# A change to a kernel

A Trainium2 kernel in Tile for eight cores. Each change is traced through the code before it is run; then its result is given, and at the end why.

## The inputs

From the reference program:

~~~python
D_MODEL = 1024
BATCH = 1
SEQ = 1024
DEPTH = 1
GRID_W = 64
CTX_LEN = 256
D_SSD = D_MODEL
SSD_HEADDIM = 64
SSD_HEADS = D_SSD // SSD_HEADDIM
SSD_GROUPS = 4
SSD_HEADS_PER_GROUP = SSD_HEADS // SSD_GROUPS
SSD_STATE = 128
CONV_W = 5
CHUNK = 128
CONV_DIM = D_SSD + 2 * SSD_GROUPS * SSD_STATE
D_FOURIER = D_MODEL // 2
FOURIER_GROUPS = 4
FOURIER_CH = D_FOURIER // FOURIER_GROUPS
D_MIX = D_SSD + D_FOURIER
D_PROJ = D_SSD + CONV_DIM + 2 * SSD_HEADS + D_FOURIER
N_EXPERT_GROUPS = 4
EXPERTS_PER_GROUP = 8
N_EXPERTS = N_EXPERT_GROUPS * EXPERTS_PER_GROUP
TOP_K_INNER = 2
D_EXPERT = D_MODEL // 2
EXPERT_BLOCK = 128
EPS = 1e-6
kernel_name = 'hybrid_ssd_fourier_hmoe_dit_block'
_drawn_inputs = setup_float32
def setup_float32(seed: int = 0) -> dict:
    key = jax.random.key(0)
    ks = jax.random.split(key, 26)
    f32 = jnp.float32
    def nrm(k, shape, scale):
        return jax.random.normal(k, shape, f32) * scale
    def gain(k, shape):
        return 1.0 + 0.05 * jax.random.normal(k, shape, f32)
    dt0 = jnp.exp(jax.random.uniform(ks[10], (DEPTH, 2, SSD_HEADS), f32,
                                     math.log(1e-3), math.log(1e-1)))
    dt_bias = dt0 + jnp.log(-jnp.expm1(-dt0))
    a_log = jnp.log(jax.random.uniform(ks[11], (DEPTH, 2, SSD_HEADS), f32, 1.0, 16.0))
    return {
        'x': nrm(ks[0], (BATCH, SEQ, D_MODEL), 1.0),
        'c': nrm(ks[1], (BATCH, D_MODEL), 1.0),
        'ctx': nrm(ks[2], (BATCH, CTX_LEN, D_MODEL), 1.0),
        'c_ctx': nrm(ks[3], (D_MODEL,), 1.0),
        'w_mod': nrm(ks[4], (DEPTH, D_MODEL, 6 * D_MODEL), D_MODEL ** -0.5),
        'b_mod': nrm(ks[5], (DEPTH, 6 * D_MODEL), 0.02),
        'norm1': gain(ks[6], (DEPTH, D_MODEL)),
        'w_in': nrm(ks[7], (DEPTH, D_MODEL, D_PROJ), D_MODEL ** -0.5),
        'conv_w': nrm(ks[8], (DEPTH, CONV_W, CONV_DIM), CONV_W ** -0.5),
        'conv_b': nrm(ks[9], (DEPTH, CONV_DIM), 0.02),
        'dt_bias': dt_bias,
        'a_log': a_log,
        'd_skip': gain(ks[12], (DEPTH, SSD_HEADS)),
        'ssd_norm': gain(ks[13], (DEPTH, D_SSD)),
        'w_four': nrm(ks[14], (DEPTH, FOURIER_GROUPS, FOURIER_CH, FOURIER_CH), FOURIER_CH ** -0.5),
        'w_out': nrm(ks[15], (DEPTH, D_MIX, D_MODEL), D_MIX ** -0.5),
        'norm2': gain(ks[16], (DEPTH, D_MODEL)),
        'w_rg': nrm(ks[17], (DEPTH, D_MODEL, N_EXPERT_GROUPS), D_MODEL ** -0.5),
        'b_rg': nrm(ks[18], (DEPTH, N_EXPERT_GROUPS), 0.01),
        'w_re': nrm(ks[19], (DEPTH, N_EXPERT_GROUPS, D_MODEL, EXPERTS_PER_GROUP), D_MODEL ** -0.5),
        'b_re': nrm(ks[20], (DEPTH, N_EXPERT_GROUPS, EXPERTS_PER_GROUP), 0.01),
        'w_eg': nrm(ks[21], (DEPTH, N_EXPERTS, D_MODEL, D_EXPERT), D_MODEL ** -0.5),
        'w_eu': nrm(ks[22], (DEPTH, N_EXPERTS, D_MODEL, D_EXPERT), D_MODEL ** -0.5),
        'w_ed': nrm(ks[23], (DEPTH, N_EXPERTS, D_EXPERT, D_MODEL), D_EXPERT ** -0.5),
        'final_norm': gain(ks[24], (D_MODEL,)),
    }
def setup_float32(seed=0):
    import zlib
    import numpy as np
    out = dict(_drawn_inputs(seed))
    spreads = {}
    factors = {'d_skip': 5.047, 'b_rg': 3.161, 'b_re': 3.959}
    for name, (base, spread) in spreads.items():
        noise = np.random.default_rng([zlib.crc32(name.encode()), seed]).standard_normal(out[name].shape)
        drawn = base * np.exp(spread * noise) if base else spread * noise
        out[name] = jnp.asarray(drawn.astype(out[name].dtype))
    for name, factor in factors.items():
        out[name] = (out[name] * factor).astype(out[name].dtype)
    return out
def setup_inputs():
    return {k: jnp.asarray(v).astype(jnp.bfloat16) for k, v in setup_float32(0).items()}
~~~

## The kernel

This version passes the check below. Parts that the changes do not touch are left out, as marked.

~~~python
import numpy as np
import ml_dtypes
import concourse.bass as bass
from concourse import mybir
BF = mybir.dt.bfloat16
F32 = mybir.dt.float32
I32 = mybir.dt.int32
AF = mybir.ActivationFunctionType
OP = mybir.AluOpType
GROUPS = [list(range(8))]
EPS = 1e-6
def input_shard_spec():
    return {}
def _dbg(tc, name, ap):
    pass
def _consts(nc):
    bf = ml_dtypes.bfloat16
    i = np.arange(128)
    c = {}
    c["ident"] = np.eye(128)
    c["mle"] = (i[:, None] <= i[None, :]) * 1.0
    c["mge"] = (i[:, None] >= i[None, :]) * 1.0
# ... lines 23 to 36 left out
    dft = np.stack([np.cos(a2), np.sin(a2)], axis=1)
    dft = dft.reshape(8, 128, 2, 512).transpose(1, 0, 2, 3).reshape(128, 8 * 2 * 512).astype(bf)
# ... lines 39 to 46 left out
_ORDER = ["ident", "mle", "mge", "mgt", "mlt", "ones", "iota", "cosc", "sinc", "alt"]
def kernel(tc, ins, outs):
    nc = tc.nc
    pid = nc.partition_id()
    g2 = pid // 2
    small_d, dft_d, vals_d, idf_d = _consts(nc)
    out = outs[0]
    V, S, T, G, SY = nc.vector, nc.scalar, nc.tensor, nc.gpsimd, nc.sync
    x_d = ins["x"][0, :, :]
    ctx_d = ins["ctx"][0, :, :]
    wmod_d = ins["w_mod"][0, :, :].rearrange("(p k) c -> p k c", k=8)
    win_d = ins["w_in"][0, :, :].rearrange("(k p) c -> p k c", p=128)
    bmod_d = ins["b_mod"]
    H2D = nc.dram_tensor("h2_all", [1024, 1024], BF)
    YD = [nc.dram_tensor("y_part%d" % i, [1152, 512], BF) for i in range(2)]
    from contextlib import ExitStack
    es = ExitStack()
    pp = es.enter_context(tc.tile_pool(name="pp", bufs=1))
    ps = es.enter_context(tc.psum_pool(name="ps", bufs=8))
    def bank(dtype=F32, n=None, name="bank"):
        if n is None:
            n = 512 if dtype == F32 else 1024
        return ps.tile([128, n], dtype, tag="bank", name=name)
    X = mybir.AxisListType.X
    cst = pp.tile([128, 128 * len(_ORDER)], BF, name="cst")
    C = {k: cst[:, 128 * n:128 * (n + 1)] for n, k in enumerate(_ORDER)}
    rows = pp.tile([128, 8, 512], F32, name="rows")
    yT_all = pp.tile([128, 8, 128], BF, name="yT_all")
    fT_all = pp.tile([128, 9, 128], BF, name="fT_all")
    xm = pp.tile([128, 1024], BF, name="xm")
    wr = pp.tile([128, 8, 36], BF, name="wr")
    wr32 = pp.tile([128, 8, 36], F32, name="wr32")
    brow = pp.tile([128, 36], BF, name="brow")
    fnrow = pp.tile([128, 1024], BF, name="fnrow")
    vals = pp.tile([128, 8, 4, 4], BF, name="vals")
    idf = pp.tile([128, 128], F32, name="idf")
    KINDS = (("w_eg", 8), ("w_eu", 8), ("w_ed", 4))
    def wtiles(pool):
        return {kind: pool.tile([128, a, 4096 // a], BF, tag=kind, name=kind) for kind, a in KINDS}
    def wload(w, kind, e, eng=None):
        sv = ins[kind][0, :, :, :].rearrange("e (k p) f -> e p k f", p=128)
        (eng or SY).dma_start(out=w, in_=sv[bass.ds(e, 1), :, :, :].rearrange("e p k f -> (e p) k f"))
    def wload3(w, e):
        for kind, _ in KINDS:
            wload(w[kind][:], kind, e)
    pwA = es.enter_context(tc.tile_pool(name="pwA", bufs=1))
    pwo = es.enter_context(tc.tile_pool(name="pwo", bufs=1))
    wout = pwo.tile([128, 8, 1024], BF, tag="big", name="wout")
    woutf = pwo.tile([128, 4, 1024], BF, tag="small", name="woutf")
    pa = ExitStack()
    p1 = pa.enter_context(tc.tile_pool(name="p1", bufs=1))
    hh = ExitStack()
    ph = hh.enter_context(tc.tile_pool(name="ph", bufs=1, side="right"))
    pe = ExitStack()
    pe1 = pe.enter_context(tc.tile_pool(name="pe1", bufs=1))
    sqs = [pe1.tile([128, 1024], BF, name="sq%d" % i) for i in range(2)]
    cc = pe1.tile([128, 8, 2], BF, name="cc")
    SY.dma_start(out=cc[:, :, 0], in_=ins["c"][0, :].rearrange("(p k) -> p k", k=8))
    S.dma_start(out=cc[:, :, 1], in_=ins["c_ctx"][:].rearrange("(p k) -> p k", k=8))
    wmA = pe1.tile([128, 8, 256], BF, name="wmA")
    SY.dma_start(out=wmA[:], in_=wmod_d[:, :, bass.ds(pid * 256, 256)])
    bA = pe1.tile([128, 2], BF, name="bA")
    S.dma_start(out=bA[:], in_=bmod_d[0, bass.ds(pid * 256, 256)].rearrange("(c p) -> p c", p=128))
    S.dma_start(out=cst[:], in_=small_d[:, :])
    n1 = pe1.tile([128, 8], BF, name="n1")
    S.dma_start(out=n1[:], in_=ins["norm1"][0, :].rearrange("(k p) -> p k", p=128))
    wc = ph.tile([128, 8, 512], BF, name="wc")
    wt = ph.tile([128, 8, 132], BF, name="wt")
    wf = pe1.tile([128, 8, 128], BF, name="wf")
    wcol = [pid * 128 + 1024, g2 * 128 + 2048, g2 * 128 + 2560, pid * 128]
    def wcload(j):
        SY.dma_start(out=wc[:, :, 128 * j:128 * (j + 1)], in_=win_d[:, :, bass.ds(wcol[j], 128)])
    xr = []
    for t in range(10):
        a = pe1.tile([128, 1024], BF, name="xr%d" % t)
        src = x_d[128 * t:128 * (t + 1), :] if t < 8 else ctx_d[128 * (t - 8):128 * (t - 7), :]
        SY.dma_start(out=a[:], in_=src)
        xr.append(a)
        if t == 7:
            wcload(0)
    SY.dma_start(out=wf[:], in_=win_d[:, :, bass.ds(g2 * 128 + 3104, 128)])
    wcload(1)
    for d in range(2):
        SY.dma_start(out=wt[:, :, 128 + 2 * d:130 + 2 * d], in_=win_d[:, :, bass.ds(pid * 2 + 3072 + 16 * d, 2)])
    wcload(2)
    wcload(3)
    w4 = p1.tile([128, 64], BF, name="w4")
    G.dma_start(out=w4[:], in_=ins["w_four"][0, :, :, :].rearrange("g c d -> (g c) d")[bass.ds(g2 * 128, 128), bass.ds((pid % 2) * 64, 64)])
    cw = p1.tile([128, 5, 3], BF, name="cw")
    cb_ = p1.tile([128, 3], BF, name="cb_")
    choff = [pid * 128, g2 * 128 + 1024, g2 * 128 + 1536]
    for j in range(2):
        G.dma_start(out=cw[:, :, j], in_=ins["conv_w"][0, :, bass.ds(choff[j], 128)].rearrange("k p -> p k"))
        G.dma_start(out=cb_[:, j:j + 1], in_=ins["conv_b"][0, bass.ds(choff[j], 128)].rearrange("(p o) -> p o", o=1))
    sf = pe1.tile([128, 8, 2], F32, name="sf")
    sc_ = p1.tile([128, 8, 2, 2], BF, name="sc_")
# ... lines 143 to 145 left out
    mA = pe1.tile([128, 2, 2], F32, name="mA")
# ... lines 147 to 152 left out
    modA = pe1.tile([128, 8, 4], F32, name="modA")
    with tc.collective(replica_groups=GROUPS, shared_outs=[modA[:]], sems=1) as cl:
        inc = cl.remote_dma_broadcast_einops(modA[:], mA[:].rearrange("p c v -> p (c v)"), remote_sem=cl.sems[0], repeat="R p f -> S p R f")
        cl.wait_inc(cl.sems[0], inc, acquire=[modA[:]])
    alog = p1.tile([128, 2, 2], BF, name="alog")
    dtb = p1.tile([128, 2, 2], BF, name="dtb")
    G.dma_start(out=dtb[:], in_=ins["dt_bias"][0:1, :, bass.ds(pid * 2, 2)].partition_broadcast(128).rearrange("p o d h -> p (o d) h"))
    G.dma_start(out=alog[:], in_=ins["a_log"][0:1, :, bass.ds(pid * 2, 2)].partition_broadcast(128).rearrange("p o d h -> p (o d) h"))
    j = 2
    G.dma_start(out=cw[:, :, j], in_=ins["conv_w"][0, :, bass.ds(choff[j], 128)].rearrange("k p -> p k"))
    G.dma_start(out=cb_[:, j:j + 1], in_=ins["conv_b"][0, bass.ds(choff[j], 128)].rearrange("(p o) -> p o", o=1))
    dsk = p1.tile([128, 1], BF, name="dsk")
    for h in range(2):
        G.dma_start(out=dsk[64 * h:64 * (h + 1), :], in_=ins["d_skip"][0:1, bass.ds(pid * 2 + h, 1)].partition_broadcast(64).rearrange("p o d -> p (o d)"))
    snw = p1.tile([128, 8], BF, name="snw")
    n2row = p1.tile([128, 1024], BF, name="n2row")
    zero = p1.tile([128, 512], BF, name="zero")
    G.memset(zero[:], 0.0)
    G.dma_start(out=snw[:], in_=ins["ssd_norm"][0, :].rearrange("(k p) -> p k", p=128))
    G.dma_start(out=xm[:], in_=x_d[bass.ds(pid * 128, 128), :])
    G.dma_start(out=n2row[:], in_=ins["norm2"][0:1, :].partition_broadcast(128).rearrange("p o d -> p (o d)"))
    G.dma_start(out=fnrow[:], in_=ins["final_norm"][:].unsqueeze(0).partition_broadcast(128).rearrange("p o d -> p (o d)"))
    G.dma_start(out=wr[:, :, 0:4], in_=ins["w_rg"][0, :, :].rearrange("(p k) e -> p k e", k=8))
    for g in range(4):
        G.dma_start(out=wr[:, :, 4 + 8 * g:12 + 8 * g], in_=ins["w_re"][0, g, :, :].rearrange("(p k) e -> p k e", k=8))
    G.dma_start(out=brow[:, 0:4], in_=ins["b_rg"][0:1, :].partition_broadcast(128).rearrange("p o d -> p (o d)"))
    G.dma_start(out=brow[:, 4:36], in_=ins["b_re"][0:1, :, :].partition_broadcast(128).rearrange("p o g e -> p (o g e)"))
    G.dma_start(out=vals[:], in_=vals_d[:, :].rearrange("p (r g v) -> p r g v", r=8, g=4))
    G.dma_start(out=idf[:], in_=idf_d[:, :])
    wmB = ph.tile([128, 8, 512], BF, name="wmB")
    SY.dma_start(out=wmB[:], in_=wmod_d[:, :, bass.ds(pid * 512 + 2048, 512)])
    bBr = ph.tile([128, 512], BF, name="bBr")
    SY.dma_start(out=bBr[:], in_=bmod_d[0:1, bass.ds(pid * 512 + 2048, 512)].partition_broadcast(128).rearrange("p o d -> p (o d)"))
    s1 = pe1.tile([128, 2, 8], F32, name="s1")
    b1 = pe1.tile([128, 2, 8], F32, name="b1")
    hT = ph.tile([128, 8, 1280], BF, name="hT")
    ev = 0
    for n0, n in ((0, 4), (4, 4), (8, 2)):
        ss = pe1.tile([128, 4], F32, name="ss%d" % n0)
        for i in range(n):
            t = n0 + i
            sq = sqs[t % 2]
            if t % 2 == 0:
                S.activation(sq[:], xr[t][:], AF.Square, accum_out=ss[:, i:i + 1])
            else:
                V.scalar_tensor_tensor(sq[:], xr[t][:], 1.0, xr[t][:], OP.mult, OP.mult, accum_out=ss[:, i:i + 1])
        V.tensor_scalar(ss[:, 0:n], ss[:, 0:n], 1.0 / 1024, EPS, OP.mult, OP.add)
        S.activation(ss[:, 0:n], ss[:, 0:n], AF.Ln)
        S.activation(ss[:, 0:n], ss[:, 0:n], AF.Exp, scale=-0.5)
        for i in range(n):
            V.tensor_scalar(xr[n0 + i][:], xr[n0 + i][:], ss[:, i:i + 1], None, OP.mult)
        if n0 == 0:
            mv = modA[:].rearrange("p r (c v) -> p r c v", v=2)
            for v in range(2):
                V.scalar_tensor_tensor(s1[:, v, :].rearrange("p (r c) -> p r c", c=2), mv[:, 4:8, :, v], 1.0, n1[:].rearrange("p (r c) -> p r c", c=2), OP.add, OP.mult)
                V.tensor_copy(b1[:, v, :].rearrange("p (r c) -> p r c", c=2), mv[:, 0:4, :, v])
        v = 0 if n0 < 8 else 1
        for k in range(8):
            b = bank(BF)
            for i in range(n):
                T.transpose(b[:, 128 * i:128 * (i + 1)], xr[n0 + i][:, 128 * k:128 * (k + 1)], C["ident"])
            dst = hT[:, k, 128 * n0:128 * (n0 + n)]
            if ev % 2 == 0:
                S.activation(dst, b[:, 0:128 * n], AF.Identity, scale=s1[:, v, k:k + 1], bias=b1[:, v, k:k + 1])
            else:
                V.tensor_scalar(dst, b[:, 0:128 * n], s1[:, v, k:k + 1], b1[:, v, k:k + 1], OP.mult, OP.add)
            ev += 1
    ab = p1.tile([128, 128], BF, name="ab")
    b = bank()
    T.matmul(b[:, 0:64], lhsT=C["cosc"], rhs=w4[:], start=True, stop=True)
    b2 = bank()
    T.matmul(b2[:, 0:64], lhsT=C["sinc"], rhs=w4[:], start=True, stop=True)
    V.tensor_copy(ab[:, 0:64], b[:, 0:64])
    V.tensor_copy(ab[:, 64:128], b2[:, 0:64])
    wfT = pe1.tile([128, 8, 128], BF, name="wfT")
    b = bank(BF)
    for k in range(8):
        T.transpose(b[:, 128 * k:128 * (k + 1)], wf[:, k, :], C["ident"])
    V.tensor_copy(wfT[:], b[:].rearrange("p (k q) -> p k q", k=8))
    for hf in range(2):
        b = bank()
        for k in range(4):
            T.matmul(b[:, 128 * k:128 * (k + 1)], lhsT=wfT[:, 4 * hf + k, :], rhs=ab[:], start=True, stop=True)
        V.tensor_copy(wt[:, 4 * hf:4 * hf + 4, 0:128], b[:].rearrange("p (k q) -> p k q", k=4))
    dg = p1.tile([128, 3, 5, 128], BF, name="dg")
    cwf = p1.tile([128, 5, 3], F32, name="cwf")
    cbf = p1.tile([128, 3], F32, name="cbf")
    def taps(j):
        V.tensor_copy(cwf[:, :, j], cw[:, :, j])
        V.tensor_copy(cbf[:, j:j + 1], cb_[:, j:j + 1])
        for k in range(5):
            V.tensor_scalar(dg[:, j, k, :], C["ident"], cwf[:, k, j:j + 1], None, OP.mult)
    pe.close()
    pl = ExitStack()
    l1 = pl.enter_context(tc.tile_pool(name="l1", bufs=1, reuse_waits="tile"))
    l2 = pl.enter_context(tc.tile_pool(name="l2", bufs=2, reuse_waits="tile"))
    dft = l1.tile([128, 8, 2, 512], BF, name="dft")
    for a in range(2):
        SY.dma_start(out=dft[:, :, a, :], in_=dft_d[:, :].rearrange("p (k t l) -> p k t l", k=8, t=2)[:, :, a, :])
    W = [wtiles(pwA)]
    SY.dma_start(out=wout[:], in_=ins["w_out"][0, 0:1024, :].rearrange("(k p) c -> p k c", p=128))
    SY.dma_start(out=woutf[:], in_=ins["w_out"][0, 1024:1536, :].rearrange("(k p) c -> p k c", p=128))
    wload3(W[0], pid)
    for i in range(2):
        for j in range(2):
            SY.dma_start(out=YD[i][512 * j:512 * (j + 1), :].rearrange("(p a) c -> p a c", p=128), in_=zero[:].unsqueeze(1).to_broadcast([128, 4, 512]))
    xab = p1.tile([128, 8, 128], BF, name="xab")
    dtr = p1.tile([128, 10, 4], F32, name="dtr")
    ul = ph.tile([128, 3, 1028], BF, name="ul")
    uc = ph.tile([128, 2, 260], BF, name="uc")
    for j in range(3):
        V.memset(ul[:, j, 0:2], 0.0)
        V.memset(ul[:, j, 1026:1028], 0.0)
    V.memset(uc[:, :, 0:2], 0.0)
    V.memset(uc[:, :, 258:260], 0.0)
    zs = p1.tile([128, 1024], BF, name="zs")
    xl = l1.tile([128, 3, 1280], BF, name="xl")
    def proj(j, hf):
        b = bank()
        o, n = (512 * hf, 512) if hf < 2 else (1024, 256)
        for k in range(8):
            T.matmul(b[:, 0:n], lhsT=wc[:, k, 128 * j:128 * (j + 1)], rhs=hT[:, k, o:o + n], start=(k == 0), stop=(k == 7))
        return b
    def proj_u(j, hf):
        b = proj(j, hf)
        if hf < 2:
            V.tensor_copy(ul[:, j, 2 + 512 * hf:2 + 512 * (hf + 1)], b[:])
        else:
            V.tensor_copy(uc[:, j, 2:258], b[:, 0:256])
    def conv(j, hf):
        b = bank()
        o, n = (512 * hf, 512) if hf < 2 else (1024, 256)
        for k in range(5):
            src = ul[:, j, 512 * hf + k:512 * hf + k + 512] if hf < 2 else uc[:, j, k:k + 256]
            T.matmul(b[:, 0:n], lhsT=dg[:, j, k, :], rhs=src, start=(k == 0), stop=(k == 4))
        S.activation(xl[:, j, o:o + n], b[:, 0:n], AF.Silu, bias=cbf[:, j:j + 1])
    for j in range(2):
        for hf in range(3):
            proj_u(j, hf)
        taps(j)
    for t in [8, 9, 0, 1, 2, 3, 4, 5, 6, 7]:
        b = bank()
        lo = 0 if t < 8 else 128
        for k in range(8):
            T.matmul(b[:, lo:132], lhsT=hT[:, k, 128 * t:128 * (t + 1)], rhs=wt[:, k, lo:132], start=(k == 0), stop=(k == 7))
        if t < 8:
            S.copy(xab[:, t, :], b[:, 0:128])
        V.tensor_tensor(dtr[:, t, :], b[:, 128:132], dtb[:].rearrange("p d h -> p (d h)"), OP.add)
    dtf = dtr[:].rearrange("p t d -> p (t d)")
    na = l1.tile([128, 4], F32, name="na")
    S.activation(na[:], alog[:].rearrange("p d h -> p (d h)"), AF.Exp)
    V.tensor_scalar(na[:], na[:], -1.0, None, OP.mult)
    t1 = l1.tile([128, 40], F32, name="t1")
    t2 = l1.tile([128, 40], F32, name="t2")
# ... lines 307 to 310 left out
    dtv = l1.tile([128, 10, 4], F32, name="dtv")
    V.tensor_tensor(dtv[:].rearrange("p t d -> p (t d)"), t1[:], t2[:], OP.add)
    da = l1.tile([128, 10, 4], F32, name="da")
    V.tensor_tensor(da[:], dtv[:], na[:].unsqueeze(1).to_broadcast([128, 10, 4]), OP.mult)
    dah = l1.tile([128, 10, 4], BF, name="dah")
    V.tensor_copy(dah[:], da[:])
    dal = l1.tile([128, 10, 4], BF, name="dal")
    V.tensor_tensor(dal[:], da[:], dah[:], OP.subtract)
    for j in range(2):
        for hf in range(3):
# ... lines 321 to 324 left out
    for hf in range(2):
        conv(2, hf)
    for hf in range(2):
        b = proj(3, hf)
        S.activation(zs[:, 512 * hf:512 * (hf + 1)], b[:], AF.Silu)
    b = bank()
    for k in range(8):
        for a in range(2):
            T.matmul(b[:], lhsT=sc_[:, k, a, 0:1].to_broadcast([128, 128]), rhs=wmB[:, k, :], start=(k + a == 0), stop=(k + a == 8))
    mB = ph.tile([128, 512], F32, name="mB")
    V.tensor_tensor(mB[:], b[:], bBr[:], OP.add)
    with tc.collective(replica_groups=GROUPS, shared_outs=[rows[:]], sems=1) as cl:
        inc = cl.remote_dma_broadcast_einops(rows[:], mB[:], remote_sem=cl.sems[0], repeat="R p f -> S p R f")
        cl.wait_inc(cl.sems[0], inc, acquire=[rows[:]])
    hh.close()
    pwB = es.enter_context(tc.tile_pool(name="pwB", bufs=2, side="right", reuse_waits="tile"))
    for g in range(1, 3):
        W.append(wtiles(pwB))
        wload3(W[g], pid + 8 * g)
    dec = l1.tile([128, 10, 4], F32, name="dec")
    tot = l1.tile([128, 10, 4], F32, name="tot")
    for d, m in ((0, "mgt"), (1, "mlt")):
        b = bank()
        bv = b[:, 0:20].rearrange("p (t h) -> p t h", h=2)
        T.matmul(bv, lhsT=C[m], rhs=dah[:, :, 2 * d:2 * d + 2], start=True, stop=False)
        T.matmul(bv, lhsT=C[m], rhs=dal[:, :, 2 * d:2 * d + 2], start=False, stop=True)
        S.activation(dec[:, :, 2 * d:2 * d + 2], bv, AF.Exp)
    b = bank()
# ... lines 353 to 355 left out
    wst = l1.tile([128, 10, 4], F32, name="wst")
    V.tensor_tensor(wst[:], dec[:], dtv[:], OP.mult)
    xt = l1.tile([128, 10, 128], BF, name="xt")
    bt = l1.tile([128, 10, 128], BF, name="bt")
    for j, dst in ((0, xt), (1, bt)):
# ... lines 361 to 365 left out
    hin = l1.tile([128, 8, 4, 64], BF, name="hin")
    st = l1.tile([128, 10, 256], BF, name="st")
    for t in [8, 9, 0, 7, 1, 6, 2, 5, 3, 4]:
        xw = l2.tile([128, 2, 2, 64], BF, name="xw")
# ... lines 370 to 374 left out
    for d, order in ((0, [8, 9, 0, 1, 2, 3, 4, 5, 6, 7]), (1, [9, 8, 7, 6, 5, 4, 3, 2, 1, 0])):
        cur = None
        for i, t in enumerate(order):
# ... lines 378 to 385 left out
            nx = l2.tile([128, 2, 64], F32, name="hc%d" % d)
# ... lines 387 to 390 left out
    f_send = l1.tile([64, 8, 128], BF, name="f_send")
    be, bo, bm = bank(), bank(), bank()
# ... lines 393 to 398 left out
    fe = l1.tile([64, 512], F32, name="fe")
# ... lines 400 to 409 left out
    snf = l1.tile([128, 8], F32, name="snf")
# ... lines 411 to 417 left out
    y_send = l1.tile([128, 8, 128], BF, name="y_send")
    dskf = l1.tile([128, 1], F32, name="dskf")
    V.tensor_copy(dskf[:], dsk[:])
    masks = cst[:, 128:384].rearrange("p (d l) -> p d l", d=2)
    for t in range(8):
        sl = slice(128 * t, 128 * (t + 1))
        b = bank()
        T.matmul(b[:, 0:128], lhsT=xl[:, 1, sl], rhs=xl[:, 2, sl], start=True, stop=True)
        cbm = l2.tile([128, 2, 128], BF, name="cbm")
        V.tensor_tensor(cbm[:], b[:, 0:128].unsqueeze(1).to_broadcast([128, 2, 128]), masks, OP.mult)
        R = l2.tile([128, 2, 2, 128], BF, name="R")
# ... lines 429 to 433 left out
        E = l2.tile([128, 2, 128], BF, name="E")
# ... lines 435 to 437 left out
        eA = l2.tile([128, 4, 128], BF, name="eA")
        S.activation(eA[:].rearrange("p h l -> p (h l)"), b[:], AF.Exp)
        M = l2.tile([128, 2, 2, 128], BF, name="M")
        for d in range(2):
            V.tensor_tensor(M[:, d, :, :], E[:], cbm[:, d, :].unsqueeze(1).to_broadcast([128, 2, 128]), OP.mult)
        cs = l2.tile([128, 4, 128], BF, name="cs")
        V.tensor_tensor(cs[:], eA[:], xl[:, 2, sl].unsqueeze(1).to_broadcast([128, 4, 128]), OP.mult)
        xd = l2.tile([128, 2, 2, 64], BF, name="xd")
# ... lines 446 to 454 left out
        yv = l2.tile([128, 128], BF, name="yv")
# ... lines 456 to 463 left out
    pwC = es.enter_context(tc.tile_pool(name="pwC", bufs=1, reuse_waits="tile"))
    W.append(wtiles(pwC))
    qr = ExitStack()
    q0 = qr.enter_context(tc.tile_pool(name="q0", bufs=1, side="right", reuse_waits="tile"))
    q1 = es.enter_context(tc.tile_pool(name="q1", bufs=1, reuse_waits="tile"))
    ysq = q0.tile([128, 8, 128], BF, name="ysq")
    S.activation(ysq[:], yT_all[:], AF.Square)
    for kind, a in KINDS:
        S.copy(W[3][kind][:, 0, 0:1], ysq[:, 0, 0:1])
    wload3(W[3], pid + 24)
    b = bank()
    for k in range(8):
        T.matmul(b[:, 0:2], lhsT=ysq[:, k, :], rhs=C["ones"][:, 0:2], start=(k == 0), stop=(k == 7))
    r1 = q1.tile([128, 4], F32, name="r1")
    V.tensor_scalar(r1[:, 0:1], b[:, 0:1], 1.0 / 1024, EPS, OP.mult, OP.add)
    S.activation(r1[:, 0:1], r1[:, 0:1], AF.Ln)
    S.activation(r1[:, 0:1], r1[:, 0:1], AF.Exp, scale=-0.5)
    x1 = q1.tile([128, 1024], F32, name="x1")
    for hf in range(2):
        sl = slice(512 * hf, 512 * (hf + 1))
        bf_ = bank()
        for k in range(4):
            T.matmul(bf_[:], lhsT=fT_all[:, 2 * k + 1, :], rhs=woutf[:, k, sl], start=(k == 0), stop=(k == 3))
        by = bank()
        for k in range(8):
            T.matmul(by[:], lhsT=yT_all[:, k, :], rhs=wout[:, k, sl], start=(k == 0), stop=(k == 7))
        fsb = q0.tile([128, 512], F32, name="fsb%d" % hf)
        S.copy(fsb[:], bf_[:])
        V.scalar_tensor_tensor(fsb[:], by[:], r1[:, 0:1], fsb[:], OP.mult, OP.add)
        V.tensor_tensor(fsb[:], fsb[:], g1r[:, sl], OP.mult)
        V.tensor_tensor(x1[:, sl], fsb[:], xm[:, sl], OP.add)
    _dbg(tc, "x1", x1[:])
    sq2 = q0.tile([128, 1024], BF, name="sq2")
    S.activation(sq2[:], x1[:], AF.Square, accum_out=r1[:, 1:2])
    V.tensor_scalar(r1[:, 1:2], r1[:, 1:2], 1.0 / 1024, EPS, OP.mult, OP.add)
    S.activation(r1[:, 1:2], r1[:, 1:2], AF.Ln)
    S.activation(r1[:, 1:2], r1[:, 1:2], AF.Exp, scale=-0.5)
    h2 = q0.tile([128, 1024], F32, name="h2")
    V.scalar_tensor_tensor(h2[:], x1[:], r1[:, 1:2], G2r, OP.mult, OP.mult)
    V.tensor_tensor(h2[:], h2[:], sh2r, OP.add)
    h2b = q0.tile([128, 1024], BF, name="h2b")
    S.copy(h2b[:], h2[:])
    with tc.collective(replica_groups=GROUPS, shared_outs=[H2D[:, :]], sems=1) as cl:
        inc = cl.remote_dma_broadcast_einops(H2D[:, :], h2b[:], remote_sem=cl.sems[0], repeat="R p c -> S (R p) c")
        cl.wait_inc(cl.sems[0], inc, acquire=[H2D[:, :]])
    h2T = q0.tile([128, 8, 128], F32, name="h2T")
    h2v = h2[:].rearrange("p (q k) -> p q k", k=8)
    for hf in range(2):
# ... lines 512 to 518 left out
    lg = q1.tile([128, 36], F32, name="lg")
    V.tensor_tensor(lg[:], b[:, 0:36], brow[:], OP.add)
    gm = q1.tile([128, 8], F32, name="gm")
    V.reduce_max(gm[:, 0:1], lg[:, 0:4], axis=mybir.AxisListType.X)
    V.tensor_scalar(gm[:, 1:2], gm[:, 0:1], -1.0, None, OP.mult)
    oh = q1.tile([128, 4], F32, name="oh")
    V.tensor_scalar(oh[:], lg[:, 0:4], gm[:, 0:1], None, OP.is_equal)
    ge = q1.tile([128, 4], F32, name="ge")
    S.activation(ge[:], lg[:, 0:4], AF.Exp, bias=gm[:, 1:2], accum_out=gm[:, 2:3])
    le = q1.tile([128, 4, 8], F32, name="le")
    V.tensor_tensor(le[:], lg[:, 4:36].rearrange("p (g e) -> p g e", g=4), oh[:].unsqueeze(2).to_broadcast([128, 4, 8]), OP.mult)
    sel = q1.tile([128, 8], F32, name="sel")
    V.tensor_reduce(sel[:], le[:].rearrange("p g e -> p e g"), axis=mybir.AxisListType.X, op=OP.add)
    mx = q1.tile([128, 8], F32, name="mx")
# ... lines 533 to 538 left out
    e1 = q1.tile([128, 2, 8], F32, name="e1")
# ... lines 540 to 542 left out
    gd = q1.tile([128, 4, 8], BF, name="gd")
    V.tensor_tensor(gd[:], oh[:].unsqueeze(2).to_broadcast([128, 4, 8]), e1[:, 0, :].unsqueeze(1).to_broadcast([128, 4, 8]), OP.mult)
    gall = q1.tile([128, 8, 32], BF, name="gall")
# ... lines 546 to 551 left out
    q2 = qs.enter_context(tc.tile_pool(name="q2", bufs=2, side="right", reuse_waits="tile"))
    gl = q1.tile([128, 8, 4], F32, name="gl")
    V.tensor_copy(gl[:], gall[:].rearrange("p r (g j) -> p r g j", j=8)[:, :, :, bass.ds(pid, 1)].rearrange("p r g o -> p r (g o)"))
    V.tensor_copy(vals[:, :, :, 3], gl[:])
    nrow = q1.tile([128, 1], F32, name="nrow")
    V.tensor_scalar(nrow[:], vals[:, 0, 0, 0:1], -1.0, -1024.0, OP.mult, OP.add)
    def positions(gates, n, nm):
        mk = q1.tile([128, 8, n], BF, name="mk" + nm)
        V.tensor_scalar(mk[:], gates, 0.0, None, OP.is_gt)
        pm = q1.tile([128, 8, n], BF, name="pm" + nm)
# ... lines 562 to 567 left out
        pos = q1.tile([128, 8, n], F32, name="pos" + nm)
# ... lines 569 to 571 left out
    NB = 5
    inf = q1.tile([128, NB, 4], F32, name="inf")
    ix = q1.tile([128, NB, 2], F32, name="ix")
    ii = q1.tile([128, NB, 2], I32, name="ii")
    def index(col, pcol, vcol):
        b = bank()
        for r in range(8):
            P = q2.tile([128, 128], BF, name="P", bufs=4)
            V.tensor_scalar(P[:], C["iota"], pcol(r), None, OP.is_equal)
            T.matmul(b[:, 0:4], lhsT=P[:], rhs=vcol(r), start=(r == 0), stop=(r == 7))
        V.tensor_copy(inf[:, col, :], b[:, 0:4])
    def finish(a, n):
        V.scalar_tensor_tensor(ix[:, a:a + n, 0], inf[:, a:a + n, 1], 128.0, inf[:, a:a + n, 0], OP.mult, OP.add)
        V.scalar_tensor_tensor(ix[:, a:a + n, 1], inf[:, a:a + n, 2], nrow[:], ix[:, a:a + n, 0], OP.mult, OP.add)
        V.tensor_scalar(ix[:, a:a + n, 1], ix[:, a:a + n, 1], nrow[:], None, OP.subtract)
        V.tensor_copy(ii[:, a:a + n, :], ix[:, a:a + n, :])
    def gather(col):
        xg = q2.tile([128, 1024], BF, name="xg", bufs=3)
        G.indirect_dma_start(out=xg[:], out_offset=None, in_=H2D[:, :], in_offset=bass.IndirectOffsetOnAxis(ap=ii[:, col, 0:1], axis=0))
        return xg
    def up(xg, ws):
# ... lines 593 to 596 left out
        xgT = q2.tile([128, 8, 128], BF, name="xgT")
# ... lines 598 to 603 left out
        sg = q2.tile([128, 512], F32, name="sg")
        S.activation(sg[:], bg[:], AF.Silu)
        ha = q2.tile([128, 4, 128], BF, name="ha", bufs=NB)
        V.tensor_tensor(ha[:].rearrange("p j q -> p (j q)"), sg[:], bu[:], OP.mult)
        return ha
    def down(col, ha, ws, hf, add):
        b = bank()
        for j in range(4):
            T.matmul(b[:], lhsT=ha[:, j, :], rhs=ws["w_ed"][:, j, 512 * hf:512 * (hf + 1)], start=(j == 0), stop=(j == 3))
        yo = q2.tile([128, 512], BF, name="yo", bufs=5)
        S.activation(yo[:], b[:], AF.Copy, scale=inf[:, col, 3:4])
        kw = dict(compute_op=OP.add) if add else dict(bounds_check=1023, oob_is_err=False)
        return G.indirect_dma_start(out=YD[hf][:, :], out_offset=bass.IndirectOffsetOnAxis(ap=ii[:, col, 1:2], axis=0), in_=yo[:], in_offset=None, **kw)
# ... lines 617 to 621 left out
    XG = [gather(g) for g in range(2)]
    mka = q1.tile([128, 8, 32], BF, name="mka")
# ... lines 624 to 627 left out
    cnt = q1.tile([128, 32], F32, name="cnt")
    V.tensor_scalar(cnt[:], b[:, 0:32], -129.0, 1.0 / 128, OP.add, OP.mult)
    th = q1.tile([128, 32, 7], F32, name="th")
    V.tensor_tensor(th[:], cnt[:].unsqueeze(2).to_broadcast([128, 32, 7]), C["iota"][:, 0:7].unsqueeze(1).to_broadcast([128, 32, 7]), OP.is_ge)
    ex = q1.tile([128, 32], F32, name="ex")
    V.tensor_reduce(ex[:], th[:], axis=X, op=OP.add)
    cu = ex
    for i, st_ in enumerate((1, 2, 4, 8, 16)):
        nx = q1.tile([128, 32], F32, name="cu%d" % i)
# ... lines 637 to 639 left out
    pidf = q1.tile([128, 1], F32, name="pidf")
    V.tensor_copy(pidf[:], C["iota"][:, bass.ds(pid, 1)])
    def flex(it):
        nm = "x%d" % it
        fx = q1.tile([128, 8], F32, name="fx" + nm)
        V.tensor_scalar(fx[:, 0:1], pidf[:], 8.0 * it, None, OP.add)
        cm = q1.tile([128, 2, 32], F32, name="cm" + nm)
# ... lines 647 to 649 left out
        ei = q1.tile([128, 2], I32, name="ei" + nm)
# ... lines 651 to 654 left out
        big = pwo.tile([128, 2, 8, 512], BF, tag="big", name="wgu" + nm)
        sml = pwo.tile([128, 4, 1024], BF, tag="small", name="wd" + nm)
# ... lines 657 to 659 left out
        sel1 = q1.tile([128, 32], F32, name="sel" + nm)
        V.tensor_scalar(sel1[:], C["iota"][:, 0:32], fx[:, 1:2], None, OP.is_equal)
        gx = q1.tile([128, 8, 32], F32, name="gx" + nm)
        V.tensor_tensor(gx[:], gall[:], sel1[:].unsqueeze(1).to_broadcast([128, 8, 32]), OP.mult)
        gs = q1.tile([128, 8, 1], F32, name="gs" + nm)
        V.tensor_reduce(gs[:].rearrange("p r o -> p (r o)"), gx[:], axis=X, op=OP.add)
        vx = q1.tile([128, 8, 4], BF, name="vx" + nm)
# ... lines 667 to 677 left out
    HA = []
# ... lines 679 to 682 left out
    for hf in range(2):
# ... lines 684 to 694 left out
        for hf in range(2):
            down(4, ha, ws, hf, True)
    qs.close()
    q3 = es.enter_context(tc.tile_pool(name="q3", bufs=1, side="right", reuse_waits="tile"))
    ob = q3.tile([128, 1024], BF, name="ob")
    sq3 = q3.tile([128, 512], BF, name="sq3")
    for hf in range(2):
        sl = slice(512 * hf, 512 * (hf + 1))
        rcv = q3.tile([128, 8, 512], BF, name="rcv%d" % hf)
        with tc.collective(replica_groups=GROUPS, shared_outs=[rcv[:]], sems=1) as cl:
            inc = cl.remote_dma_broadcast_einops(rcv[:], YD[hf][0:1024, :], remote_sem=cl.sems[0], rearrange="R (S t) d -> S t R d")
            cl.wait_inc(cl.sems[0], inc, acquire=[rcv[:]])
        b = bank()
        for r in range(8):
            T.matmul(b[:], lhsT=C["ident"], rhs=rcv[:, r, :], start=(r == 0), stop=(r == 7))
        tm = q3.tile([128, 512], F32, name="tm%d" % hf)
        V.tensor_tensor(tm[:], b[:], g2r[:, sl], OP.mult)
        V.tensor_tensor(x1[:, sl], x1[:, sl], tm[:], OP.add)
        S.activation(sq3[:], x1[:, sl], AF.Square, accum_out=r1[:, 2 + hf:3 + hf])
    V.tensor_tensor(r1[:, 2:3], r1[:, 2:3], r1[:, 3:4], OP.add)
    V.tensor_scalar(r1[:, 2:3], r1[:, 2:3], 1.0 / 1024, EPS, OP.mult, OP.add)
    S.activation(r1[:, 2:3], r1[:, 2:3], AF.Ln)
    S.activation(r1[:, 2:3], r1[:, 2:3], AF.Exp, scale=-0.5)
    V.scalar_tensor_tensor(ob[:], x1[:], r1[:, 2:3], fnrow[:], OP.mult, OP.mult)
    oall = q3.tile([128, 8, 1024], BF, name="oall")
    with tc.collective(replica_groups=GROUPS, shared_outs=[oall[:]], sems=1) as cl:
        inc = cl.remote_dma_broadcast_einops(oall[:], ob[:], remote_sem=cl.sems[0], repeat="R p f -> S p R f")
        cl.wait_inc(cl.sems[0], inc, acquire=[oall[:]])
    SY.dma_start(out=out[0, :, :].rearrange("(r p) d -> p r d", p=128), in_=oall[:])
    es.close()
~~~

## The check

Each version is built for the chip and then run in the instruction-level simulator with its race detector on. The run must end, and the outputs must be finite and agree with the reference within bounds. A version can fail by a data race, a semaphore race, a deadlock, NaN or inf, wrong values, a read of memory that it has not written, or a refusal by the build. The simulator fills memory that was never written with NaN and refuses most reads of bytes that still belong to an earlier tile. Tile gives a tile its slot at its first write; tiles of one tag take their slots in the order in which the code first writes them, while other ready work may be reordered; a deadlock over slots is found when the kernel is built.

## Change 1, to the kernel above

~~~diff
--- before.py
+++ after.py
@@ -68,6 +68,10 @@
             n = 512 if dtype == F32 else 1024
         return ps.tile([128, n], dtype, tag="bank", name=name)
     X = mybir.AxisListType.X
+    ET = mybir.EngineType
+    ALL = {ET.PE, ET.Activation, ET.Pool, ET.DVE, ET.SP}
+    def rstd(dst, src):
+        G.tensor_scalar(dst, src, EPS, -0.5, OP.add, OP.pow)
     cst = pp.tile([128, 128 * len(_ORDER)], BF, name="cst")
     C = {k: cst[:, 128 * n:128 * (n + 1)] for n, k in enumerate(_ORDER)}
     rows = pp.tile([128, 8, 512], F32, name="rows")
@@ -100,6 +104,8 @@
     pe = ExitStack()
     pe1 = pe.enter_context(tc.tile_pool(name="pe1", bufs=1))
     sqs = [pe1.tile([128, 1024], BF, name="sq%d" % i) for i in range(2)]
+    man = ExitStack()
+    man.enter_context(tc.manual_schedule(engines=ALL))
     cc = pe1.tile([128, 8, 2], BF, name="cc")
     SY.dma_start(out=cc[:, :, 0], in_=ins["c"][0, :].rearrange("(p k) -> p k", k=8))
     S.dma_start(out=cc[:, :, 1], in_=ins["c_ctx"][:].rearrange("(p k) -> p k", k=8))
@@ -122,10 +128,11 @@
         src = x_d[128 * t:128 * (t + 1), :] if t < 8 else ctx_d[128 * (t - 8):128 * (t - 7), :]
         SY.dma_start(out=a[:], in_=src)
         xr.append(a)
+        if t == 3:
+            wcload(0)
         if t == 7:
-            wcload(0)
+            wcload(1)
     SY.dma_start(out=wf[:], in_=win_d[:, :, bass.ds(g2 * 128 + 3104, 128)])
-    wcload(1)
     for d in range(2):
         SY.dma_start(out=wt[:, :, 128 + 2 * d:130 + 2 * d], in_=win_d[:, :, bass.ds(pid * 2 + 3072 + 16 * d, 2)])
     wcload(2)
@@ -183,57 +190,56 @@
     SY.dma_start(out=wmB[:], in_=wmod_d[:, :, bass.ds(pid * 512 + 2048, 512)])
     bBr = ph.tile([128, 512], BF, name="bBr")
     SY.dma_start(out=bBr[:], in_=bmod_d[0:1, bass.ds(pid * 512 + 2048, 512)].partition_broadcast(128).rearrange("p o d -> p (o d)"))
+    SY.dma_start(out=wout[:], in_=ins["w_out"][0, 0:1024, :].rearrange("(k p) c -> p k c", p=128))
+    SY.dma_start(out=woutf[:], in_=ins["w_out"][0, 1024:1536, :].rearrange("(k p) c -> p k c", p=128))
     s1 = pe1.tile([128, 2, 8], F32, name="s1")
     b1 = pe1.tile([128, 2, 8], F32, name="b1")
     hT = ph.tile([128, 8, 1280], BF, name="hT")
-    ev = 0
-    for n0, n in ((0, 4), (4, 4), (8, 2)):
+    def norm_rows(n0, n):
         ss = pe1.tile([128, 4], F32, name="ss%d" % n0)
         for i in range(n):
             t = n0 + i
             sq = sqs[t % 2]
             if t % 2 == 0:
-                S.activation(sq[:], xr[t][:], AF.Square, accum_out=ss[:, i:i + 1])
+                S.activation(sq[:], xr[t][:], AF.Square, scale=1.0 / 32, accum_out=ss[:, i:i + 1])
             else:
-                V.scalar_tensor_tensor(sq[:], xr[t][:], 1.0, xr[t][:], OP.mult, OP.mult, accum_out=ss[:, i:i + 1])
-        V.tensor_scalar(ss[:, 0:n], ss[:, 0:n], 1.0 / 1024, EPS, OP.mult, OP.add)
-        S.activation(ss[:, 0:n], ss[:, 0:n], AF.Ln)
-        S.activation(ss[:, 0:n], ss[:, 0:n], AF.Exp, scale=-0.5)
+                V.scalar_tensor_tensor(sq[:], xr[t][:], 1.0 / 1024, xr[t][:], OP.mult, OP.mult, accum_out=ss[:, i:i + 1])
+        rstd(ss[:, 0:n], ss[:, 0:n])
         for i in range(n):
             V.tensor_scalar(xr[n0 + i][:], xr[n0 + i][:], ss[:, i:i + 1], None, OP.mult)
-        if n0 == 0:
-            mv = modA[:].rearrange("p r (c v) -> p r c v", v=2)
-            for v in range(2):
-                V.scalar_tensor_tensor(s1[:, v, :].rearrange("p (r c) -> p r c", c=2), mv[:, 4:8, :, v], 1.0, n1[:].rearrange("p (r c) -> p r c", c=2), OP.add, OP.mult)
-                V.tensor_copy(b1[:, v, :].rearrange("p (r c) -> p r c", c=2), mv[:, 0:4, :, v])
+    def modvec():
+        mv = modA[:].rearrange("p r (c v) -> p r c v", v=2)
+        for v in range(2):
+            V.scalar_tensor_tensor(s1[:, v, :].rearrange("p (r c) -> p r c", c=2), mv[:, 4:8, :, v], 1.0, n1[:].rearrange("p (r c) -> p r c", c=2), OP.add, OP.mult)
+            V.tensor_copy(b1[:, v, :].rearrange("p (r c) -> p r c", c=2), mv[:, 0:4, :, v])
+    def flip(n0, n):
         v = 0 if n0 < 8 else 1
         for k in range(8):
             b = bank(BF)
             for i in range(n):
                 T.transpose(b[:, 128 * i:128 * (i + 1)], xr[n0 + i][:, 128 * k:128 * (k + 1)], C["ident"])
             dst = hT[:, k, 128 * n0:128 * (n0 + n)]
-            if ev % 2 == 0:
+            if k % 2 == 0:
                 S.activation(dst, b[:, 0:128 * n], AF.Identity, scale=s1[:, v, k:k + 1], bias=b1[:, v, k:k + 1])
             else:
                 V.tensor_scalar(dst, b[:, 0:128 * n], s1[:, v, k:k + 1], b1[:, v, k:k + 1], OP.mult, OP.add)
-            ev += 1
     ab = p1.tile([128, 128], BF, name="ab")
-    b = bank()
-    T.matmul(b[:, 0:64], lhsT=C["cosc"], rhs=w4[:], start=True, stop=True)
-    b2 = bank()
-    T.matmul(b2[:, 0:64], lhsT=C["sinc"], rhs=w4[:], start=True, stop=True)
-    V.tensor_copy(ab[:, 0:64], b[:, 0:64])
-    V.tensor_copy(ab[:, 64:128], b2[:, 0:64])
     wfT = pe1.tile([128, 8, 128], BF, name="wfT")
-    b = bank(BF)
-    for k in range(8):
-        T.transpose(b[:, 128 * k:128 * (k + 1)], wf[:, k, :], C["ident"])
-    V.tensor_copy(wfT[:], b[:].rearrange("p (k q) -> p k q", k=8))
-    for hf in range(2):
-        b = bank()
-        for k in range(4):
-            T.matmul(b[:, 128 * k:128 * (k + 1)], lhsT=wfT[:, 4 * hf + k, :], rhs=ab[:], start=True, stop=True)
-        V.tensor_copy(wt[:, 4 * hf:4 * hf + 4, 0:128], b[:].rearrange("p (k q) -> p k q", k=4))
+    def fold1():
+        b = bank()
+        T.matmul(b[:, 0:64], lhsT=C["cosc"], rhs=w4[:], start=True, stop=True)
+        T.matmul(b[:, 64:128], lhsT=C["sinc"], rhs=w4[:], start=True, stop=True)
+        S.copy(ab[:], b[:, 0:128])
+    def fold2():
+        b = bank(BF)
+        for k in range(8):
+            T.transpose(b[:, 128 * k:128 * (k + 1)], wf[:, k, :], C["ident"])
+        S.copy(wfT[:], b[:].rearrange("p (k q) -> p k q", k=8))
+        for hf in range(2):
+            b = bank()
+            for k in range(4):
+                T.matmul(b[:, 128 * k:128 * (k + 1)], lhsT=wfT[:, 4 * hf + k, :], rhs=ab[:], start=True, stop=True)
+            S.copy(wt[:, 4 * hf:4 * hf + 4, 0:128], b[:].rearrange("p (k q) -> p k q", k=4))
     dg = p1.tile([128, 3, 5, 128], BF, name="dg")
     cwf = p1.tile([128, 5, 3], F32, name="cwf")
     cbf = p1.tile([128, 3], F32, name="cbf")
@@ -242,20 +248,6 @@
         V.tensor_copy(cbf[:, j:j + 1], cb_[:, j:j + 1])
         for k in range(5):
             V.tensor_scalar(dg[:, j, k, :], C["ident"], cwf[:, k, j:j + 1], None, OP.mult)
-    pe.close()
-    pl = ExitStack()
-    l1 = pl.enter_context(tc.tile_pool(name="l1", bufs=1, reuse_waits="tile"))
-    l2 = pl.enter_context(tc.tile_pool(name="l2", bufs=2, reuse_waits="tile"))
-    dft = l1.tile([128, 8, 2, 512], BF, name="dft")
-    for a in range(2):
-        SY.dma_start(out=dft[:, :, a, :], in_=dft_d[:, :].rearrange("p (k t l) -> p k t l", k=8, t=2)[:, :, a, :])
-    W = [wtiles(pwA)]
-    SY.dma_start(out=wout[:], in_=ins["w_out"][0, 0:1024, :].rearrange("(k p) c -> p k c", p=128))
-    SY.dma_start(out=woutf[:], in_=ins["w_out"][0, 1024:1536, :].rearrange("(k p) c -> p k c", p=128))
-    wload3(W[0], pid)
-    for i in range(2):
-        for j in range(2):
-            SY.dma_start(out=YD[i][512 * j:512 * (j + 1), :].rearrange("(p a) c -> p a c", p=128), in_=zero[:].unsqueeze(1).to_broadcast([128, 4, 512]))
     xab = p1.tile([128, 8, 128], BF, name="xab")
     dtr = p1.tile([128, 10, 4], F32, name="dtr")
     ul = ph.tile([128, 3, 1028], BF, name="ul")
@@ -266,7 +258,6 @@
     V.memset(uc[:, :, 0:2], 0.0)
     V.memset(uc[:, :, 258:260], 0.0)
     zs = p1.tile([128, 1024], BF, name="zs")
-    xl = l1.tile([128, 3, 1280], BF, name="xl")
     def proj(j, hf):
         b = bank()
         o, n = (512 * hf, 512) if hf < 2 else (1024, 256)
@@ -286,10 +277,36 @@
             src = ul[:, j, 512 * hf + k:512 * hf + k + 512] if hf < 2 else uc[:, j, k:k + 256]
             T.matmul(b[:, 0:n], lhsT=dg[:, j, k, :], rhs=src, start=(k == 0), stop=(k == 4))
         S.activation(xl[:, j, o:o + n], b[:, 0:n], AF.Silu, bias=cbf[:, j:j + 1])
-    for j in range(2):
-        for hf in range(3):
-            proj_u(j, hf)
-        taps(j)
+    norm_rows(0, 4)
+    modvec()
+    fold1()
+    flip(0, 4)
+    norm_rows(4, 4)
+    proj_u(0, 0)
+    flip(4, 4)
+    norm_rows(8, 2)
+    proj_u(1, 0)
+    proj_u(0, 1)
+    proj_u(1, 1)
+    flip(8, 2)
+    fold2()
+    proj_u(0, 2)
+    proj_u(1, 2)
+    pe.close()
+    pl = ExitStack()
+    l1 = pl.enter_context(tc.tile_pool(name="l1", bufs=1, reuse_waits="tile"))
+    l2 = pl.enter_context(tc.tile_pool(name="l2", bufs=2, reuse_waits="tile"))
+    dft = l1.tile([128, 8, 2, 512], BF, name="dft")
+    for a in range(2):
+        SY.dma_start(out=dft[:, :, a, :], in_=dft_d[:, :].rearrange("p (k t l) -> p k t l", k=8, t=2)[:, :, a, :])
+    W = [wtiles(pwA)]
+    wload3(W[0], pid)
+    for i in range(2):
+        for j in range(2):
+            SY.dma_start(out=YD[i][512 * j:512 * (j + 1), :].rearrange("(p a) c -> p a c", p=128), in_=zero[:].unsqueeze(1).to_broadcast([128, 4, 512]))
+    xl = l1.tile([128, 3, 1280], BF, name="xl")
+    taps(0)
+    taps(1)
     for t in [8, 9, 0, 1, 2, 3, 4, 5, 6, 7]:
         b = bank()
         lo = 0 if t < 8 else 128
@@ -336,6 +353,7 @@
     with tc.collective(replica_groups=GROUPS, shared_outs=[rows[:]], sems=1) as cl:
         inc = cl.remote_dma_broadcast_einops(rows[:], mB[:], remote_sem=cl.sems[0], repeat="R p f -> S p R f")
         cl.wait_inc(cl.sems[0], inc, acquire=[rows[:]])
+    man.close()
     hh.close()
     pwB = es.enter_context(tc.tile_pool(name="pwB", bufs=2, side="right", reuse_waits="tile"))
     for g in range(1, 3):
@@ -475,9 +493,8 @@
     for k in range(8):
         T.matmul(b[:, 0:2], lhsT=ysq[:, k, :], rhs=C["ones"][:, 0:2], start=(k == 0), stop=(k == 7))
     r1 = q1.tile([128, 4], F32, name="r1")
-    V.tensor_scalar(r1[:, 0:1], b[:, 0:1], 1.0 / 1024, EPS, OP.mult, OP.add)
-    S.activation(r1[:, 0:1], r1[:, 0:1], AF.Ln)
-    S.activation(r1[:, 0:1], r1[:, 0:1], AF.Exp, scale=-0.5)
+    V.tensor_scalar(r1[:, 0:1], b[:, 0:1], 1.0 / 1024, None, OP.mult)
+    rstd(r1[:, 0:1], r1[:, 0:1])
     x1 = q1.tile([128, 1024], F32, name="x1")
     for hf in range(2):
         sl = slice(512 * hf, 512 * (hf + 1))
@@ -494,10 +511,8 @@
         V.tensor_tensor(x1[:, sl], fsb[:], xm[:, sl], OP.add)
     _dbg(tc, "x1", x1[:])
     sq2 = q0.tile([128, 1024], BF, name="sq2")
-    S.activation(sq2[:], x1[:], AF.Square, accum_out=r1[:, 1:2])
-    V.tensor_scalar(r1[:, 1:2], r1[:, 1:2], 1.0 / 1024, EPS, OP.mult, OP.add)
-    S.activation(r1[:, 1:2], r1[:, 1:2], AF.Ln)
-    S.activation(r1[:, 1:2], r1[:, 1:2], AF.Exp, scale=-0.5)
+    S.activation(sq2[:], x1[:], AF.Square, scale=1.0 / 32, accum_out=r1[:, 1:2])
+    rstd(r1[:, 1:2], r1[:, 1:2])
     h2 = q0.tile([128, 1024], F32, name="h2")
     V.scalar_tensor_tensor(h2[:], x1[:], r1[:, 1:2], G2r, OP.mult, OP.mult)
     V.tensor_tensor(h2[:], h2[:], sh2r, OP.add)
@@ -710,11 +725,9 @@
         tm = q3.tile([128, 512], F32, name="tm%d" % hf)
         V.tensor_tensor(tm[:], b[:], g2r[:, sl], OP.mult)
         V.tensor_tensor(x1[:, sl], x1[:, sl], tm[:], OP.add)
-        S.activation(sq3[:], x1[:, sl], AF.Square, accum_out=r1[:, 2 + hf:3 + hf])
+        S.activation(sq3[:], x1[:, sl], AF.Square, scale=1.0 / 32, accum_out=r1[:, 2 + hf:3 + hf])
     V.tensor_tensor(r1[:, 2:3], r1[:, 2:3], r1[:, 3:4], OP.add)
-    V.tensor_scalar(r1[:, 2:3], r1[:, 2:3], 1.0 / 1024, EPS, OP.mult, OP.add)
-    S.activation(r1[:, 2:3], r1[:, 2:3], AF.Ln)
-    S.activation(r1[:, 2:3], r1[:, 2:3], AF.Exp, scale=-0.5)
+    rstd(r1[:, 2:3], r1[:, 2:3])
     V.scalar_tensor_tensor(ob[:], x1[:], r1[:, 2:3], fnrow[:], OP.mult, OP.mult)
     oall = q3.tile([128, 8, 1024], BF, name="oall")
     with tc.collective(replica_groups=GROUPS, shared_outs=[oall[:]], sems=1) as cl:
~~~

### Trace

1. The hunks in order.
- Helpers: `ET`, `ALL` and `rstd`, one GpSimd add-then-pow instruction.
- `man` opens `tc.manual_schedule(engines=ALL)` just before the first loads.
- `wcload(0)` and `wcload(1)` move to t = 3 and t = 7; these write `wc` columns 0:128 and 128:256.
- The loads of `wout` and `woutf` move up (pool `pwo`). The norm loop becomes `norm_rows`, `modvec` and `flip`. The fold becomes `fold1` (one bank where two were used) and `fold2`, with ScalarE evacuation.
- `pe.close()`, the `l1`/`l2` pools, `dft`, `W[0]`, the `YD` zeroing and `xl` move down.
- Calls are interleaved: norms, flips and `proj_u(0..1, 0..2)`; then pool changes, then `taps(0)` and `taps(1)`.
- `man.close()` comes after the `rows` collective.
- Three later norms use `rstd`, two with `scale=1.0 / 32`.

2. Is `rstd` legal? Its operands are `ss[:, 0:n]` and `r1[:, i:i+1]`, all F32 in SBUF. The Trainium skill (PSUM) says GpSimd cannot touch PSUM. The one sum that starts in PSUM, `b[:, 0:1]`, is first moved by `V.tensor_scalar(r1[:, 0:1], b[:, 0:1], 1.0 / 1024, None, OP.mult)`, so GpSimd sees only `r1`. The Trainium skill does not say whether GpSimd accepts pow; that remains a small build risk.

3. Is the arithmetic equal? Square with scale 1/32 gives x²/1024 per element, so `accum_out` is the mean square. The VectorE arm computes (x · 1/1024) · x, the same. `rstd` then gives (mean + EPS)^(-0.5), which is what Ln followed by Exp with scale -0.5 gave. For t = 0, `ss[:, 0:1]` comes from ScalarE; t = 1 comes from VectorE; t = 9 is column 1 of `ss8`. In the tail, columns 2 and 3 each hold a half-row sum over 1024, and their addition is the full mean before `rstd`. For `ysq` the square is unscaled and 1/1024 is applied once. No factor is doubled. The accumulators stay F32.

4. Does each `ss` read see written bytes? `norm_rows(8, 2)` writes columns 0 and 1 and reads `ss[:, 0:2]`; the groups of four write and read 0:4. `ss0`, `ss4` and `ss8` are separate tiles. `sqs[t % 2]` is overwritten only by the same engine parity and nobody reads it. Closed.

5. `fold1` places two products in one bank: columns 0:64, then 64:128, both `start=True`. Does the second erase the first? The Trainium skill (PSUM) states that a first matmul clears written-bits over the bank, not data. The first product is already a finished single-matmul group, so nothing accumulates onto it. `S.copy(ab[:], b[:, 0:128])` depends on both matmuls and reads 128 written columns. `fold2` repeats the four-slice arrangement and reads the full `wfT` and `ab`.

6. Who writes `hT` before each `proj_u`? `flip(0, 4)` writes columns 0:512, and `proj_u(0, 0)` and `proj_u(1, 0)` read 0:512. `flip(4, 4)` writes 512:1024 before `proj_u(0, 1)` and `proj_u(1, 1)`. `flip(8, 2)` writes 1024:1280 before `proj_u(0, 2)` and `proj_u(1, 2)`. `s1` and `b1` are filled for both v by `modvec()` ahead of the first flip. The parity test `k % 2` agrees with `ev % 2`, since each group has eight steps.

7. `wc` for j = 0 and 1 is loaded in the t loop, and `wcload(2)` and `wcload(3)` follow. `wt` columns 128:132 come from DMA and 0:128 from `fold2`, both before the t loop that reads `wt[:, k, lo:132]`. `ul` edges are set by `V.memset` before the calls. `taps` reads `cw`, loaded early, and the `cst` identity, which lies in `pp` and outlives `pe1`. `xl` is bound before any `conv` call; the closure finds it. The left-out lines 321 to 324 are presumably its first callers and come after that binding.

8. Can fixed order close a cycle? With all five engines in code order, a wait can point backward in code only, unless a slot is needed from a later release. Eight "bank" slots: `fold1` takes one, `flip(0, 4)` takes eight. The ninth allocation waits for `S.copy(ab[:], ...)`, which precedes the flip's ScalarE evacuations. On VectorE the order is `norm_rows(0, 4)`, `modvec`, odd-k evacuations, `norm_rows(4, 4)`, then the `proj_u(0, 0)` copy. PE reaches `proj_u(0, 0)` after `flip(0, 4)`, whose banks drain without anything later. In the middle, `flip(4, 4)` needs xr4 to xr7 scaled by VectorE, which waits for `rstd` on GpSimd, whose earlier work is loads, a memset, the first collective (step 9) and the `rstd` of `norm_rows(0, 4)`. At the end, `fold2` takes three banks and `proj_u` two more; every holder is evacuated by an earlier instruction. No cycle.

9. GpSimd now runs `rstd` behind its DMA issues and possibly the first collective. That collective needs only `mA`, computed before it by lines partly left out (143 to 152), whose inputs are loaded ahead of it. All cores run the same order, so each core sends before it needs `rstd`. The `rows` collective needs `mB` from `wmB`, `bBr` and `sc_`, all loaded or computed earlier. Neither semaphore's `wait_inc` or `acquire` changes. `rows` is in `pp` and has no earlier tenant, so a peer's early write hits nobody.

10. Pool change: `pe.close()` now follows the last readers of `xr`, `wfT`, `wf`, `s1`, `b1` and `modA`. Is anything in `pe1` used later? `taps` uses `cwf`, `cbf` and `dg` in `p1`; `sc_` is in `p1`; `wc`, `wt` and `wmB` are in `ph`. None. `dft` on SY then waits for the `pe1` releases, and the later SY loads stand behind it. All releasing instructions lie earlier in code, and `wmB` and `bBr` are ahead of `dft` in the SY order.

11. `wout` and `woutf` are written earlier, into `pwo`, opened before `pa`. Their tags "big" and "small" get next tenants only in `flex`, partly left out, long afterwards; the first-write order is unchanged. `zero` is set by `G.memset` before the SY `YD` writes. `W[0]` lives in `pwA`, and `wload3(W[0], pid)` still follows `wtiles`.

12. Space: the pools hold the same tiles as before and nest in the same way; only `ul`, `uc`, `xab`, `dtr` and `zs` are declared while `pe1` is open. Roughly, `pp` 30, `pwA` 24, `pwo` 24, `ph` 49, `p1` 12 and `pe1` 33 KiB make about 172 KiB, clear of the 208 KiB that the Trainium skill (SBUF) gives as usable.

13. `man.close()` precedes `hh.close()`, so `pwB` loads wait for `ph` releases under ordinary scheduling. `l1` opens inside the manual span and closes outside it; dependencies are tracked per tile, so the span boundary removes no wait.

14. Weighing: no printed line shows a lost dependency, a double factor or an unwritten read. The riskiest new access is `dft`'s write over the `pe1` bytes, closed by `pe.close()` standing after `proj_u(1, 2)`. What remains open is the builder's treatment of pow on GpSimd and of the manual span around a collective and a pool change; a failure there would appear as a refusal or a deadlock. The forecast is a pass.

Verdict before the run: it passes the check (chance of passing: 69 in 100).

### Result

The version was refused by the build.

~~~text
AssertionError: tensor_scalar on nc.gpsimd: op0=add and op1=pow must each be one of bypass, add, subtract, mult, max, min, is_equal, is_gt, is_ge, is_le, is_lt, the Pool engine's TENSOR_SCALAR op set (neuron-cc: NCC_IXCG966 "Instruction engine check failed (Pool)"; a bit-vector op pair is a Vector-engine-only form there, NCC_IBIR766). not_equal and the bit-vector ops run on nc.vector.tensor_scalar; divide, pow, mod and abs_max on neither engine's tensor_scalar
~~~

## Trying a fix

The message refuses a `tensor_scalar` on `nc.gpsimd` with op0=add and op1=pow. The only printed line with that pair is the body of `rstd`, which change 1 added; `norm_rows(0, 4)` is its first caller. Add is in the Pool list and pow is not, and the message rules pow out of VectorE's `tensor_scalar` too, so renaming the engine would not help. Step 2 of the trace left this open as a small build risk. All four call sites hand over a mean square in SBUF, so a repair must supply (mean + EPS)^(-0.5) by legal operations. Doing it inside `rstd` mends every caller at once: an add, then the Ln and Exp that the passing kernel used. The factor 1/1024 is already applied upstream and must not return.

~~~diff
--- before.py
+++ after.py
@@ -72,5 +72,7 @@
     ALL = {ET.PE, ET.Activation, ET.Pool, ET.DVE, ET.SP}
     def rstd(dst, src):
-        G.tensor_scalar(dst, src, EPS, -0.5, OP.add, OP.pow)
+        V.tensor_scalar(dst, src, EPS, None, OP.add)
+        S.activation(dst, dst, AF.Ln)
+        S.activation(dst, dst, AF.Exp, scale=-0.5)
     cst = pp.tile([128, 128 * len(_ORDER)], BF, name="cst")
     C = {k: cst[:, 128 * n:128 * (n + 1)] for n, k in enumerate(_ORDER)}
~~~

Exp(-0.5 · Ln(mean + EPS)) is the required value, and all three instructions have forms that the passing kernel uses. In the manual span the VectorE add follows the squares, and ScalarE's Ln and Exp precede the VectorE scaling, so every wait points backward in code; no tile or slot is added. The remaining risk is what the refusal hid: the rest of the manual span, with its pool change and second collective, has not been built before. A pass is likelier than not. Chance of passing: 75 in 100.

The patched version passed the check.

The run confirms that the refusal is gone and that the manual span with its pool change and both collectives builds and passes; it was not run on a chip. The patch cures the fault. It gives up the norm on GpSimd: Ln and Exp return to ScalarE and the EPS add goes to VectorE. `G.tensor_scalar` with `OP.add` alone would stay inside the printed list.

## Why change 1 failed

The rule comes from the message: both ops of a Pool `tensor_scalar` must be in that instruction's own set, whatever the operands' memory and dtype. Before the change every norm took its root through ScalarE's Ln and Exp, and the `tensor_scalar` before them held only a multiply and an add on VectorE, so no printed line asked for a power.

On a chip. The build refuses this version, so no program exists and nothing reaches a chip.

The trace in hindsight. Step 2 asked the right question, "Is `rstd` legal?", but tested only operand memory and dtype. It left pow as "a small build risk", and step 14 carried that into a pass. The assumption was that an op nobody had shown to be legal is probably accepted. The printed code gave warning: the kernel before the change used Ln then Exp for every norm and printed no pow, so `OP.pow` on `G` was a new engine and op pair, used by all four kinds of norm. The exact op list is in the message, not in the printed code.

Step 14 also left open the manual span around a collective and a pool change; the patched version keeps both and passes. Steps 3, 6 and 8, recounted, hold: t = 9 is column 1 of `ss8`, `modvec()` comes before `flip(0, 4)`, and `fold2` takes one bank plus two. Step 7 leaned on "presumably" for lines left out.

To carry over. When a change moves arithmetic into a Pool `tensor_scalar`, check both ops of the pair against the set that instruction accepts, apart from memory and dtype; pow is not in it, and by the message VectorE's `tensor_scalar` does not take pow either. An op new to the kernel there is a main risk rather than a footnote.
